# A change to a kernel

A Trainium2 kernel in raw Bass. Each change is traced through the code before it is run; then its result is given, and at the end why.

## The inputs

From the reference program:

~~~python
D_MODEL = 1024
BATCH = 1
SEQ = 512
DEPTH = 2
GRID_W = 64
CTX_LEN = 256
N_MOD = 6
LN_EPS = 1e-6
DEEPNORM_ALPHA = (2 * DEPTH) ** 0.25
DEEPNORM_BETA = (8 * DEPTH) ** -0.25
MLA_HEADS = 8
MLA_Q_RANK = 384
MLA_KV_RANK = 256
MLA_NOPE = 64
MLA_ROPE = 32
MLA_V = 64
MLA_SCALE = (MLA_NOPE + MLA_ROPE) ** -0.5
ROPE_BASE = 10000.0
ATTN_BLOCK = 128
GLA_HEADS = 4
GLA_DK = 64
GLA_DV = 128
GLA_GATE_RANK = 16
GLA_TAU = 16.0
GLA_CHUNK = 64
EV_WIDTHS = (MLA_Q_RANK, MLA_KV_RANK, MLA_ROPE,
             GLA_HEADS * GLA_DK, GLA_HEADS * GLA_DK, GLA_HEADS * GLA_DV, GLA_HEADS * GLA_DV,
             GLA_GATE_RANK, GLA_GATE_RANK)
EV_SPLITS = tuple(sum(EV_WIDTHS[:i + 1]) for i in range(len(EV_WIDTHS) - 1))
EV_IN = sum(EV_WIDTHS)
MIX_OUT = MLA_HEADS * MLA_V + GLA_HEADS * GLA_DV
RG_WIDTH = 1280
RG_BLOCKS = 10
RG_BW = RG_WIDTH // RG_BLOCKS
RG_CONV = 4
RG_CONV_LEFT = 2
RG_C = 8.0
PEER_HEADS = 8
PEER_NK = 128
PEER_N = PEER_NK * PEER_NK
PEER_TOPK = 16
~~~

The reference program's inputs, by name, type and shape:

~~~text
x: float32 [1, 512, 1024]
c: float32 [1, 1024]
ctx: float32 [1, 256, 1024]
c_ctx: float32 [1024]
mod_w: float32 [2, 1024, 6144]
mod_b: float32 [2, 6144]
ln_g: float32 [2, 2, 1024]
ln_b: float32 [2, 2, 1024]
ev_w_in: float32 [1, 1024, 2240]
ev_q_norm: float32 [1, 384]
ev_kv_norm: float32 [1, 256]
ev_w_uq: float32 [1, 384, 768]
ev_w_ukv: float32 [1, 256, 1024]
ev_gla_wa2: float32 [1, 2, 16, 256]
ev_gla_ba: float32 [1, 2, 256]
ev_gla_norm: float32 [1, 512]
ev_w_out: float32 [1, 1024, 1024]
od_w_in: float32 [1, 1024, 2560]
od_conv_w: float32 [1, 4, 1280]
od_conv_b: float32 [1, 1280]
od_gate_w: float32 [1, 2, 2, 10, 128, 128]
od_gate_b: float32 [1, 2, 2, 1280]
od_lambda: float32 [1, 2, 1280]
od_w_out: float32 [1, 1280, 1024]
peer_wq: float32 [2, 1024, 2048]
peer_k1: float32 [2, 128, 128]
peer_k2: float32 [2, 128, 128]
peer_u: float32 [2, 16384, 1024]
peer_v: float32 [2, 16384, 1024]
~~~

## The kernel

This version passes the check below. Parts that the changes do not touch are left out, as marked.

~~~python
from contextlib import ExitStack, contextmanager
from itertools import count
import numpy as np
import concourse.bass as bass
from concourse import mybir
F32 = mybir.dt.float32
F16 = mybir.dt.float16
I32 = mybir.dt.int32
U32 = mybir.dt.uint32
ALU = mybir.AluOpType
ACT = mybir.ActivationFunctionType
AX = mybir.AxisListType
P = 128
# ... lines 14 to 32 left out
PH, PK, PTOP = 8, 128, 16
# ... lines 34 to 42 left out
class InOrder:
# ... lines 44 to 47 left out
    def mark(self, ins):
        self.n += 1
        ins.then_inc(self.sem, 1)
    def wait(self):
        self.eng.wait_ge(self.sem, self.base + self.n)
    def __call__(self, ins):
        self.mark(ins)
        self.wait()
def row_to_all(ap_row, n):
    return ap_row.rearrange("(o n) -> o n", o=1).broadcast_to([P, n])
def modulation_vectors(nc, io, mods, ones, H, ident):
    LOADS = 2 * N_MOD
    with ExitStack() as c:
        sb = lambda n, s: c.enter_context(nc.sbuf_tensor(n, s, F32))
# ... lines 62 to 65 left out
        with signals(nc, "cond_in", "bias_in", "silu_done", "rows_done", "stored", "rows_in",
# ... lines 67 to 70 left out
            with nc.Block() as block:
                @block.sync
                def _(sp):
# ... lines 74 to 76 left out
                    sp.dma_start(rows[:, :], io["mod_b"].rearrange("(o n) -> o n", o=1).broadcast_to([2, LOADS * 1024])).then_inc(bias_in, 16)
# ... lines 78 to 107 left out
                def _(dve):
# ... lines 109 to 111 left out
                    with dve.Fori(0, LOADS // 3) as it:
                        for j in range(3):
                            dve.wait_ge(prod[j], it + 1)
                            piece = rows[:, bass.ds(it * 3072 + j * 1024, 1024)]
                            nc.vector.tensor_tensor(piece, piece, pm[j][0:2, :], ALU.add).then_inc(added[j], 1)
# ... lines 117 to 119 left out
def modulate_columns(nc, mods, H, hh, hl, ident, layer, shift, first_tile, tag):
    o_sh, o_sc = (layer * N_MOD + shift) * D, (layer * N_MOD + shift + 1) * D
    tiles = list(range(first_tile, TILES))
    with ExitStack() as c:
# ... lines 124 to 126 left out
        with signals(nc, "vec_in", "scaled", "modulated", "turned", "high_done", "low_done") as (
                vec_in, scaled, modulated, turned, high_done, low_done):
            with nc.Block() as block:
# ... lines 130 to 135 left out
                def _(dve):
# ... lines 137 to 141 left out
                    for i, t in enumerate(tiles):
# ... lines 143 to 145 left out
                        nc.vector.scalar_tensor_tensor(tmp[i % 2][:, :], vec[:, 2 * v + 1, :], 1.0, H[:, t, :],
                                                       ALU.add, ALU.mult).then_inc(scaled, 1)
                        dve.wait_ge(scaled, i + 1)
                        nc.vector.tensor_tensor(tmp[i % 2][:, :], tmp[i % 2][:, :], vec[:, 2 * v, :],
                                                ALU.add).then_inc(modulated, 1)
# ... lines 151 to 169 left out
def project_l0(nc, io, hh, hl, PT, V):
    with ExitStack() as c:
        sb = lambda n, s, d=F32: c.enter_context(nc.sbuf_tensor(n, s, d))
        w = [sb(f"pw{j}", [P, KD, P]) for j in range(2)]
        wh = [sb(f"pwh{j}", [P, KD, P], F16) for j in range(2)]
        wl = [sb(f"pwl{j}", [P, KD, P], F16) for j in range(2)]
        wv = sb("pwv", [P, KD, GH * GDV])
        vh = sb("pvh", [P, KD, GH * GDV], F16)
        vl = sb("pvl", [P, KD, GH * GDV], F16)
# ... lines 179 to 181 left out
        with signals(nc, "wv_in", "wv_high", "wv_cut", "v_prod", "v_copied", "w_in0", "w_in1", "w_cut", "prod", "copied",
                     "pown") as (wv_in, wv_high, wv_cut, v_prod, v_copied, w_in0, w_in1, w_cut, prod, copied, pown):
            w_in = (w_in0, w_in1)
            with nc.Block() as block:
# ... lines 186 to 192 left out
                def _(pool):
                    step = InOrder(pool, pown)
                    step(nc.gpsimd.memset(zero[:, :], 0.0))
                    zeros = zero[:, :].unsqueeze(2).broadcast_to([P, KD, P])
                    pool.sem_inc(w_cut, 2)
                    with pool.Fori(0, N_PROJ // 2) as it:
                        step.base, step.n = it * 2 + 1, 0
                        for j in range(2):
                            pool.wait_ge(w_in[j], it * 16 + 16)
                            pool.wait_ge(prod, it * 2 + (j + 1))
                            step(nc.gpsimd.tensor_tensor(wh[j][:, :, :], w[j][:, :, :], zeros, ALU.add))
# ... lines 204 to 244 left out
def latent_norms(nc, io, PT, ones):
    with ExitStack() as c:
        sb = lambda n, s: c.enter_context(nc.sbuf_tensor(n, s, F32))
# ... lines 248 to 254 left out
        with signals(nc, "ln_in", "squared", "summed", "rooted", "own", "eps_set") as (
                ln_in, squared, summed, rooted, own, eps_set):
            with nc.Block() as block:
# ... lines 258 to 278 left out
                def _(dve):
# ... lines 280 to 284 left out
                    step.mark(nc.vector.tensor_tensor(tmp[64:96, :], PT[96:128, C_MISC, :], cs[96:128, :], ALU.mult))
                    step(nc.vector.tensor_tensor(pe_rows, pe_rows, cs[64:96, :], ALU.mult))
                    step(nc.vector.tensor_tensor(pe_rows, pe_rows, tmp[64:96, :], ALU.add))
# ... lines 288 to 293 left out
def attention(nc, io, PT, MIX, ident):
    PAIRS = HEADS // 2
    with ExitStack() as c:
        sb = lambda n, s: c.enter_context(nc.sbuf_tensor(n, s, F32))
# ... lines 298 to 314 left out
        with signals(nc, *names) as (cs_in, w_in0, w_in1, proj_done, qkv_copied, roped, score, maxed, exped,
# ... lines 316 to 318 left out
            with nc.Block() as block:
# ... lines 320 to 379 left out
                def _(act):
# ... lines 381 to 384 left out
                    with act.Fori(0, PAIRS) as it:
                        for j in range(2):
# ... lines 387 to 391 left out
                            for i in range(TILES + 1):
                                if i < TILES:
# ... lines 394 to 396 left out
                                    nc.scalar.activation(prob[i % 2][:, 0:n], A[i % 2][:, 0:n], ACT.Exp, scale=MLA_SCALE,
                                                         bias=small[:, i % 2, 1:2], accum_out=small[:, i % 2, 2:3]).then_inc(exped, 1)
# ... lines 399 to 409 left out
                def _(dve):
# ... lines 411 to 414 left out
                    with dve.Fori(0, PAIRS) as it:
                        step.start(it, 28)
                        for j in range(2):
                            h6 = it * 12 + 6 * j
                            dve.wait_ge(proj_done, it * 2 + (j + 1))
                            step.mark(nc.vector.tensor_tensor(rot[64:96, 0, :], A[0][96:128, 0:TOK], cs[96:128, :], ALU.mult))
                            step(nc.vector.tensor_tensor(rot[64:96, 1, :], A[0][64:96, 0:TOK], cs[64:96, :], ALU.mult))
                            nc.vector.tensor_tensor(q[j][64:96, :], rot[64:96, 0, :], rot[64:96, 1, :], ALU.add).then_inc(roped, 1)
                            for i in range(TILES + 2):
                                if i < TILES:
                                    n = keys(i)
                                    dve.wait_ge(score, h6 + (i + 1))
                                    step(nc.vector.tensor_reduce(small[:, i % 2, 0:1], A[i % 2][:, 0:n], AX.X, ALU.max, negate=True))
# ... lines 428 to 448 left out
def gla_decays(nc, io, PT, p, g):
    LIM = 80.0 * TAU
    with ExitStack() as c:
        sb = lambda n, s: c.enter_context(nc.sbuf_tensor(f"{n}{p}", s, F32))
# ... lines 453 to 460 left out
        with signals(nc, "loaded", "reset_set", "z_prod", "z_read", "logs", "mid_diff", "cum_done", "total_diff", "exp_done",
                     "ex_used", "own", "aown") as (
                loaded, reset_set, z_prod, z_read, logs, mid_diff, cum_done, total_diff, exp_done, ex_used, own, aown):
            with nc.Block() as block:
# ... lines 465 to 505 left out
                def _(dve):
# ... lines 507 to 510 left out
                    step.mark(nc.vector.tensor_tensor_scan(cum[:, 0, :], reset[:, 0, :], z[:, 0, :], 0.0, ALU.mult, ALU.add))
                    step(nc.vector.tensor_tensor_scan(cum[:, 1, ::-1], reset[:, 1, ::-1], z[:, 1, ::-1], 0.0, ALU.mult, ALU.add))
                    for d in range(2):
                        cc = by_chunk(cum[:, d, :])
                        step.mark(nc.vector.tensor_tensor(by_chunk(z[:, d, :]), cc, cc[:, :, MID[d]:MID[d] + 1].broadcast_to([P, CHUNKS, CHUNK]), ALU.subtract))
                    step.wait()
                    nc.vector.tensor_scalar(z[:, :, :], z[:, :, :], LIM, -LIM, ALU.min, ALU.max).then_inc(mid_diff, 1)
                    for d in range(2):
                        cc = by_chunk(cum[:, d, :])
                        step.mark(nc.vector.tensor_tensor(by_chunk(az[:, d, :]), cc[:, :, LAST[d]:LAST[d] + 1].broadcast_to([P, CHUNKS, CHUNK]), cc, ALU.subtract))
                    step.wait()
                    nc.vector.memset(reset[0:1, 0, 0:1], 0.0).then_inc(total_diff, 1)
                    q, k = PT[:, C_GQ + p, :], PT[:, C_GK + p, :]
                    both = lambda a: a.unsqueeze(1).broadcast_to([a.shape[0], 2, TOK])
# ... lines 525 to 538 left out
def gla_states(nc, V, ident, p, g):
    with ExitStack() as c:
# ... lines 541 to 544 left out
        kw, S, dec = g["kw"], g["S"], g["dec"]
        with signals(nc, "turned", "copied", "update_done", "state_done", "own") as (turned, copied, update_done, state_done, own):
            with nc.Block() as block:
# ... lines 548 to 573 left out
                def _(dve):
                    step = InOrder(dve, own)
                    for d in range(2):
# ... lines 577 to 579 left out
                        for ch, nxt in zip(order[1:], order[2:]):
                            ins = nc.vector.scalar_tensor_tensor(S[:, d, nxt, :], S[:, d, ch, :], dec[:, d, ch:ch + 1], slot(ch),
                                                                 ALU.mult, ALU.add)
# ... lines 583 to 588 left out
        qe, ke, qs, S, sc = g["qe"], g["ke"], g["qs"], g["S"], g["sc"]
# ... lines 590 to 634 left out
        sb = lambda n, s: c.enter_context(nc.sbuf_tensor(n, s, F32))
# ... lines 636 to 675 left out
        sb = lambda n, s, d=F32: c.enter_context(nc.sbuf_tensor(n, s, d))
# ... lines 677 to 682 left out
             "S": sb("g_S", [P, 2, CHUNKS, GDV]),
# ... lines 684 to 703 left out
def project_and_norm(nc, io, mods, H, src, w_name, tiles, layer, which, tag, after=None, out=None):
# ... lines 705 to 711 left out
    with ExitStack() as c:
        sb = lambda n, s: c.enter_context(nc.sbuf_tensor(f"{tag}_{n}", s, F32))
# ... lines 714 to 724 left out
        with signals(nc, "mvec_in", "shifting", "modulated", "turned", "high_done", "low_done", "vec_in", "prod", "read", "var_done", "rooted", "eps_set", "scaled", "normed", "own", "pown", "stored",
                     *[f"w_in{k}" for k in range(nk)]) as (
                mvec_in, shifting, modulated, turned, high_done, low_done, vec_in, prod, read, var_done, rooted, eps_set, scaled, normed, own, pown, stored, *w_in):
            with nc.Block() as block:
# ... lines 729 to 785 left out
                def _(dve):
# ... lines 787 to 791 left out
                    def gather(i):
# ... lines 793 to 802 left out
                        step(nc.vector.scalar_tensor_tensor(yi[:, :], H[:, t, :], ALPHA, yi[:, :], ALU.mult, ALU.add))
                        for h in range(2):
                            step.mark(nc.vector.bn_stats(stats[:, i % YB, h, :], yi[:, h * 512:h * 512 + 512]))
                        step.wait()
# ... lines 807 to 812 left out
                    def modulate(i):
# ... lines 814 to 818 left out
                        nc.vector.scalar_tensor_tensor(tmp[i % 2][:, :], mvec[:, 2 * v + 1, :], 1.0, H[:, t, :],
                                                       ALU.add, ALU.mult).then_inc(shifting, 1)
                        dve.wait_ge(shifting, i + 1)
                        nc.vector.tensor_tensor(tmp[i % 2][:, :], tmp[i % 2][:, :], mvec[:, 2 * v, :], ALU.add).then_inc(modulated, 1)
# ... lines 823 to 836 left out
                def _(pool):
                    step = InOrder(pool, pown)
                    pool.wait_ge(vec_in, 64)
                    for i, t in enumerate(tiles):
                        pool.wait_ge(scaled, i + 1)
                        step(nc.gpsimd.tensor_tensor(y[i % YB][:, :], y[i % YB][:, :], vec[:, 2, :], ALU.mult))
                        nc.gpsimd.tensor_tensor(H[:, t, :], y[i % YB][:, :], vec[:, 3, :], ALU.add).then_inc(normed, 1)
def peer_scores(nc, io, hh, hl, scores, layer, first_tile):
    N = 2 * PH
# ... lines 846 to 848 left out
    with ExitStack() as c:
        w = [c.enter_context(nc.sbuf_tensor(f"sc_w{j}{layer}", [P, KD, P], F32)) for j in range(2)]
        wh = [c.enter_context(nc.sbuf_tensor(f"sc_wh{j}{layer}", [P, KD, P], F16)) for j in range(2)]
        wl = [c.enter_context(nc.sbuf_tensor(f"sc_wl{j}{layer}", [P, KD, P], F16)) for j in range(2)]
# ... lines 853 to 857 left out
        S = [c.enter_context(nc.psum_tensor(f"sc_S{j}{layer}", [P, 8, P], F32)) for j in range(2)]
        with signals(nc, "keys_in", "w_in0", "w_in1", "q_prod", "q_copied", "s_prod", "s_copied", "stored0", "stored1",
# ... lines 860 to 862 left out
            with nc.Block() as block:
# ... lines 864 to 871 left out
                def _(pool):
                    step = InOrder(pool, pown)
                    step(nc.gpsimd.memset(zero[:, :], 0.0))
                    zeros = zero[:, :].unsqueeze(2).broadcast_to([P, KD, P])
                    pool.sem_inc(w_cut, 2)
                    with pool.Fori(0, N // 2) as it:
                        step.base, step.n = it * 2 + 1, 0
                        for j in range(2):
                            pool.wait_ge(w_in[j], it * 16 + 16)
                            pool.wait_ge(q_prod, it * 2 + (j + 1))
                            step(nc.gpsimd.tensor_tensor(wh[j][:, :, :], w[j][:, :, :], zeros, ALU.add))
                            nc.gpsimd.tensor_tensor(wl[j][:, :, :], w[j][:, :, :], wh[j][:, :, :], ALU.subtract).then_inc(w_cut, 1)
                @block.tensor
                def _(pe):
                    pe.sem_inc(q_prod, 2)
                    pe.wait_ge(keys_in, 16)
                    with pe.Fori(0, N // 2) as it:
                        for j in range(2):
                            pe.wait_ge(w_cut, it * 2 + (j + 3))
                            pe.wait_ge(q_copied, it * 2 + (j + 1))
                            for a, n in spans:
                                for k in range(KD):
                                    for x, (lhs, rhs) in enumerate(three_products(wh, wl, hh, hl)):
                                        last = nc.tensor.matmul(Q[j][:, a:a + n], lhs[j][:, k, :], rhs[:, k, a:a + n],
                                                                start=(k == 0 and x == 0), stop=(k == KD - 1 and x == 2))
                            last.then_inc(q_prod, 1)
                        for j in range(2):
                            pe.wait_ge(q_copied, it * 2 + (j + 3))
                            pe.wait_ge(s_copied, it * 2 + (j + 1))
                            for t in range(nt):
                                last = nc.tensor.matmul(S[j][:, t, :], qT[j][:, t * P:t * P + P], keys[:, j, :], start=True, stop=True)
                            last.then_inc(s_prod, 1)
                @block.scalar
                def _(act):
                    dst = scores.rearrange("t p (h k) -> p t h k", h=N)
                    act.sem_inc(q_copied, 2)
                    act.sem_inc(s_prod, 2)
                    with act.Fori(0, N // 2) as it:
                        for j in range(2):
                            act.wait_ge(q_prod, it * 2 + (j + 3))
                            act.wait_ge(s_prod, it * 2 + (j + 1))
                            nc.scalar.activation(qT[j][:, 0:nt * P], Q[j][:, 0:nt * P], ACT.Copy).then_inc(q_copied, 1)
                        for j in range(2):
                            act.wait_ge(s_copied, it * 2 + (j + 3))
                            act.dma_start(dst[:, first_tile:TILES, bass.ds(it * 2 + j, 1), :].rearrange("p t o k -> p t (o k)"),
                                          so[j][:, :, :]).then_inc(stored[j], 16)
                    for j in range(2):
                        act.wait_ge(stored[j], 16 * PH + 16)
                @block.vector
                def _(dve):
                    dve.sem_inc(s_copied, 2)
                    for j in range(2):
                        dve.sem_inc(stored[j], 16)
                    with dve.Fori(0, PH) as h:
                        for j in range(2):
                            dve.wait_ge(s_prod, h * 2 + (j + 3))
                            dve.wait_ge(stored[j], h * 16 + 16)
                            nc.vector.tensor_copy(so[j][:, :, :], S[j][:, 0:nt, :]).then_inc(s_copied, 1)
RECTS = ((0, 1, 16), (1, 4, 8), (4, 8, 4), (8, 16, 1))
CAND = sum((a1 - a0) * nb for a0, a1, nb in RECTS)
def choose_and_activate(nc, io, ident, hh, hl, scores, gates, acts, layer, first_tile):
    c0 = first_tile * P
    NT = TOK - c0
    nt = NT // P
    spans = [(a, min(512, NT - a)) for a in range(0, NT, 512)]
    B = 8
    STEPS = P // B
    TURNS = 2
    E = STEPS // TURNS
    ahead, beside = (8, 6) if nt == TILES else (12, 8)
    CT = ahead + TURNS * beside
    tail = PCH - CT * nt
    PARTS = 4
    assert tail >= 2 * PARTS and tail % 2 == ahead % 4 == beside % 2 == 0
    with ExitStack() as c:
        sb = lambda n, s, d=F32: c.enter_context(nc.sbuf_tensor(f"ca_{n}{layer}", s, d))
        ur = [sb(f"ur{b}", [P, KD, P]) for b in range(2)]
        uh = [sb(f"uh{b}", [P, KD, P], F16) for b in range(2)]
        ul = [sb(f"ul{b}", [P, KD, P], F16) for b in range(2)]
        ga = [sb(f"ga{b}", [P, NT]) for b in range(2)]
        s = sb("s", [P, 2 * PH, P])
        s2 = sb("s2", [P, 2 * PH, P])
        top = sb("top", [P, PH, 2, PTOP])
        ti = sb("ti", [P, PH, 2, PTOP], U32)
        cand = sb("cand", [P, PH, CAND])
        cand2 = sb("cand2", [P, PH, CAND])
        tif = sb("tif", [P, PH, 2, PTOP])
# ... lines 959 to 968 stand in the diff
        sm = sb("sm", [P, PH, 2])
        tick = sb("tick", [1, 1])
        sel = sb("sel", [P, 3, PH, PTOP])
        iota32 = sb("iota32", [P, P])
        iota = sb("iota", [P, P], F16)
        cols = sb("cols", [P, 4, P])
        high = sb("high", [P, P], F16)
        cur = [sb(f"cur{j}", [P, 4, B]) for j in range(2)]
        hot = [sb(f"hot{j}", [P, B, 3, P], F16) for j in range(2)]
        stage = sb("stage", [P, P, P])
        A = [c.enter_context(nc.psum_tensor(f"ca_A{b}{layer}", [P, 1024], F32)) for b in range(2)]
        G = [c.enter_context(nc.psum_tensor(f"ca_G{j}{layer}", [P, B, P], F32)) for j in range(2)]
        T = G[0][:, 0:3, :]
        names = ("u_in0", "u_in1", "act_stored0", "act_stored1", "u_high", "u_cut", "first_done", "gelu_done", "iota_in", "score_in", "s_read",
                 "shifted", "exped", "chosen", "turned", "cols_done", "hot_done", "prod", "read", "gate_stored",
                 "own", "gown", "pown")
        with signals(nc, *names) as (
                u_in0, u_in1, act_stored0, act_stored1, u_high, u_cut, first_done, gelu_done, iota_in, score_in, s_read,
                shifted, exped, chosen, turned, cols_done, hot_done, prod, read, gate_stored, own, gown, pown):
            u_in, act_stored = (u_in0, u_in1), (act_stored0, act_stored1)
            u_src = io["peer_u"][layer]
            def schedule(eng, chunk, begin, midway, choose, step_of, store):
                def gates_of(n):
                    with eng.Fori(0, TURNS) as k:
                        done = 0
                        for e in range(E):
                            while done * E < beside * (e + 1):
                                chunk(n * (CT // 2) + k * (beside // 2) + (ahead // 2 + done // 2), done % 2)
                                done += 1
                            step_of(n, k, e)
                def choices_of(n, last):
                    for half in range(2):
                        if last is not None:
                            store(last, 2 * half)
                        with eng.Fori(0, ahead // 4) as k:
                            for j in range(2):
                                chunk(n * (CT // 2) + k + half * (ahead // 4), j)
                        if last is not None:
                            store(last, 2 * half + 1)
                        if half == 0:
                            midway(n)
                    choose(n)
                choices_of(0, None)
                with eng.Fori(0, nt - 1) as n:
                    begin(n)
                    gates_of(n)
                    choices_of(n + 1, n)
                gates_of(nt - 1)
                for x in range(tail):
                    if x % 2 == 0 and x // 2 < PARTS:
                        store(nt - 1, x // 2)
                    chunk((CT * nt + x) // 2, x % 2)
            with nc.Block() as block:
                @block.sync
                def _(sp):
                    sp.dma_start(iota32[:, :], io["iota"]).then_inc(iota_in, 16)
                    with sp.Fori(0, PCH // 2) as k:
                        for j in range(2):
                            sp.wait_ge(u_cut, k * 2 + (j + 1))
                            sp.dma_start(ur[j][:, :, :], u_src[bass.ds(k * 2 + j, 1)].rearrange("o p (k n) -> p (o k) n", k=KD)).then_inc(u_in[j], 16)
                @block.gpsimd
                def _(pool):
                    pool.sem_inc(u_cut, 2)
                    with pool.Fori(0, PCH // 2) as k:
                        for j in range(2):
                            pool.wait_ge(u_high, k * 2 + (j + 1))
                            pool.wait_ge(first_done, k * 2 + (j + 1))
                            nc.gpsimd.tensor_tensor(ul[j][:, :, :], ur[j][:, :, :], uh[j][:, :, :], ALU.subtract).then_inc(u_cut, 1)
                @block.tensor
                def _(pe):
                    def chunk(m, b):
                        pe.wait_ge(u_cut, m * 2 + (b + 3))
                        pe.wait_ge(gelu_done, m * 2 + (b + 1))
                        for k in range(KD):
                            for x, (lhs, rhs) in enumerate(three_products(uh, ul, hh, hl)):
                                for a, w in spans:
                                    last = nc.tensor.matmul(A[b][:, a:a + w], lhs[b][:, k, :], rhs[:, k, a:a + w],
                                                            start=(k == 0 and x == 0), stop=(k == KD - 1 and x == 2))
                        last.then_inc(first_done, 1)
                    def choose(n):
# ... lines 1049 to 1066 left out
                def _(act):
# ... lines 1068 to 1070 left out
                    def chunk(m, b):
                        if not (isinstance(m, int) and 2 * m + b == PCH - 1):
                            cast(m + b, 1 - b)
                        act.wait_ge(first_done, m * 2 + (b + 3))
                        act.wait_ge(act_stored[b], m * 16 + 16)
                        nc.scalar.activation(ga[b][:, :], A[b][:, 0:NT], ACT.Gelu).then_inc(gelu_done, 1)
                        act.wait_ge(gelu_done, m * 2 + (b + 3))
                        act.dma_start(acts[bass.ds(m * 2 + b, 1), :, 0:NT].rearrange("o p t -> p (o t)"), ga[b][:, :]).then_inc(act_stored[b], 16)
                    def load_scores(n):
                        act.wait_ge(s_read, n + 1)
                        act.dma_start(s[:, :, :], scores[bass.ds(n + (first_tile + 1), 1)].rearrange("o p (h k) -> p (o h) k", h=2 * PH)).then_inc(score_in, 16)
                    def exponentials(n):
                        act.wait_ge(shifted, n + 1)
                        nc.scalar.activation(ex[:, :, :], ex[:, :, :], ACT.Exp).then_inc(exped, 1)
                    def gate_step(n, k, e):
                        if e == 0:
                            act.wait_ge(gate_stored, n * (16 * PARTS) + 16)
                        act.wait_ge(prod, n * STEPS + k * E + (e + 3))
                        nc.scalar.activation(stage[:, :, bass.ds(k * (E * B) + e * B, B)], G[e % 2][:, :, :].rearrange("p x i -> p i x"),
                                             ACT.Copy).then_inc(read, 1)
                    def store(n, part):
                        act.wait_ge(read, n * STEPS + (STEPS + 2))
                        rows = slice(part * (P // PARTS), (part + 1) * (P // PARTS))
                        act.dma_start(gates[rows, :, bass.ds(n * P + c0, P)].rearrange("a b t -> b a t"), stage[:, rows, :]).then_inc(gate_stored, 16)
                    act.sem_inc(gelu_done, 2)
                    act.sem_inc(read, 2)
                    for b in range(2):
                        act.sem_inc(act_stored[b], 16)
                    act.sem_inc(gate_stored, 16)
                    act.dma_start(s[:, :, :], scores[first_tile].rearrange("p (h k) -> p h k", h=2 * PH)).then_inc(score_in, 16)
                    cast(0, 0)
                    schedule(act, chunk, load_scores, exponentials, lambda n: None, gate_step, store)
                    for b in range(2):
                        act.wait_ge(act_stored[b], 8 * PCH + 16)
                    act.wait_ge(gate_stored, 16 * PARTS * nt + 16)
                @block.vector
                def _(dve):
                    step = InOrder(dve, own)
                    gstep = InOrder(dve, gown)
                    def settle():
                        step.wait()
                        step.mark(nc.vector.memset(tick[:, :], 0.0))
                    def best16(src, rest, values, places):
                        n = len(src)
                        for x in range(n):
                            step.mark(nc.vector.max(values[x][:, 0:8], src[x]))
                        settle()
                        for x in range(n):
                            step.mark(nc.vector.max_index(places[x][:, 0:8], values[x][:, 0:8], src[x]))
                            step.mark(nc.vector.match_replace(rest[x], values[x][:, 0:8], src[x], -3.0e38))
                        settle()
                        for x in range(n):
                            step.mark(nc.vector.max(values[x][:, 8:16], rest[x]))
                        settle()
                        for x in range(n):
                            step.mark(nc.vector.max_index(places[x][:, 8:16], values[x][:, 8:16], rest[x]))
                        settle()
                    def choices(n):
                        step.start(n, CHOICE_STEPS)
                        dve.wait_ge(score_in, n * 16 + 16)
                        step.mark(nc.vector.memset(tick[:, :], 0.0))
                        rows = range(2 * PH)
                        best16([s[:, x, :] for x in rows], [s2[:, x, :] for x in rows],
                               [top[:, x // 2, x % 2, :] for x in rows], [ti[:, x // 2, x % 2, :] for x in rows])
                        dve.sem_inc(s_read, 1)
                        step.mark(nc.vector.tensor_scalar(tif[:, :, 0, :], ti[:, :, 0, :], float(PK), None, ALU.mult))
                        step(nc.vector.tensor_copy(tif[:, :, 1, :], ti[:, :, 1, :]))
                        at = 0
                        for a0, a1, nb in RECTS:
                            shape = [P, PH, a1 - a0, nb]
                            grid = lambda x: x[:, :, at:at + (a1 - a0) * nb].rearrange("p h (a b) -> p h a b", b=nb)
                            first = lambda x: x[:, :, 0, a0:a1].unsqueeze(3).broadcast_to(shape)
                            second = lambda x: x[:, :, 1, 0:nb].unsqueeze(2).broadcast_to(shape)
                            step.mark(nc.vector.tensor_tensor(grid(cand), first(top), second(top), ALU.add))
                            step.mark(nc.vector.tensor_tensor(grid(ci), first(tif), second(tif), ALU.add))
                            at += (a1 - a0) * nb
                        settle()
                        heads = range(PH)
                        best16([cand[:, h, :] for h in heads], [cand2[:, h, :] for h in heads],
                               [best[:, h, :] for h in heads], [pos[:, h, :] for h in heads])
# ... lines 1151 to 1166 stand in the diff
                        step(nc.vector.tensor_copy(sel[:, 0:2, :, :], whole[:, 1:3, :, :]))
                        dve.wait_ge(exped, n + 1)
                        step(nc.vector.tensor_reduce(sm[:, :, 0], ex[:, :, :], AX.X, ALU.add))
                        step(nc.vector.reciprocal(sm[:, :, 1], sm[:, :, 0]))
                        step(nc.vector.tensor_tensor(sel[:, 2, :, :], ex[:, :, :], sm[:, :, 1:2].broadcast_to([P, PH, PTOP]), ALU.mult))
                        dve.sem_inc(chosen, 1)
                        assert step.n == CHOICE_STEPS, step.n
                    dve.sem_inc(hot_done, 2)
                    dve.sem_inc(prod, 2)
                    dve.wait_ge(iota_in, 16)
                    gstep(nc.vector.tensor_copy(iota[:, :], iota32[:, :]))
                    def gates_of(n):
                        dve.wait_ge(turned, n + 1)
                        nc.vector.tensor_copy(cols[:, 0:3, :], T).then_inc(cols_done, 1)
                        dve.wait_ge(cols_done, n * 2 + 1)
                        gstep.base, gstep.n = n * (STEPS + 1) + 1, 0
                        gstep(nc.vector.tensor_copy(high[:, :], cols[:, 2, :]))
                        nc.vector.tensor_tensor(cols[:, 3, :], cols[:, 2, :], high[:, :], ALU.subtract).then_inc(cols_done, 1)
                        with dve.Fori(0, TURNS) as k:
                            gstep.base, gstep.n = n * (STEPS + 1) + k * E + 2, 0
                            for e in range(E):
                                j = e % 2
                                dve.wait_ge(prod, n * STEPS + k * E + (e + 1))
                                if e == 0:
                                    dve.wait_ge(cols_done, n * 2 + 2)
                                gstep(nc.vector.tensor_copy(cur[j][:, :, :], cols[:, :, bass.ds(k * (E * B) + e * B, B)]))
                                for x in range(B):
                                    w = lambda row: cur[j][:, row, x:x + 1]
                                    nc.vector.tensor_scalar(hot[j][:, x, 0, :], iota[:, :], w(0), None, ALU.is_equal)
                                    nc.vector.tensor_scalar(hot[j][:, x, 1, :], iota[:, :], w(1), w(2), ALU.is_equal, ALU.mult)
                                    last = nc.vector.tensor_scalar(hot[j][:, x, 2, :], iota[:, :], w(1), w(3), ALU.is_equal, ALU.mult)
                                last.then_inc(hot_done, 1)
                    choices(0)
                    with dve.Fori(0, nt - 1) as n:
# ... lines 1201 to 1207 stand in the diff
    GC = 4
    NG = PCH // GC
    pieces = [(t, h) for t in range(first_tile, TILES) for h in range(2)]
    NP = len(pieces)
    BANKS = 8
    assert 2 * NP % BANKS == 0
    with ExitStack() as c:
        sb = lambda n, s, d=F32: c.enter_context(nc.sbuf_tensor(f"ex_{n}{layer}", s, d))
        vr = [sb(f"vr{b}", [P, D]) for b in range(GC)]
        gr = [sb(f"gr{b}", [P, NT]) for b in range(GC)]
        ar = [sb(f"ar{b}", [P, NT]) for b in range(GC)]
        vh = [sb(f"vh{b}", [P, GC, D], F16) for b in range(2)]
        vl = [sb(f"vl{b}", [P, GC, D], F16) for b in range(2)]
        wh = [sb(f"wh{b}", [P, GC, NT], F16) for b in range(2)]
        wl = [sb(f"wl{b}", [P, GC, NT], F16) for b in range(2)]
        R = [c.enter_context(nc.psum_tensor(f"ex_R{b}{layer}", [P, 512], F32)) for b in range(BANKS)]
        names = ["second_done", "v_cut", "w_cut", "added", "cleared", "v_high", "w_high", "weighed"] + [f"{x}_in{b}" for x in "vga" for b in range(GC)]
        with signals(nc, *names) as sems:
            second_done, v_cut, w_cut, added, cleared, v_high, w_high, weighed = sems[:8]
            v_in, g_in, a_in = sems[8:12], sems[12:16], sems[16:20]
            v_src = io["peer_v"][layer]
            with nc.Block() as block:
                @block.sync
                def _(sp):
                    with sp.Fori(0, NG) as g:
                        for x in range(GC):
                            s = g * GC + x
                            sp.wait_ge(w_cut, s + 1)
                            sp.dma_start(gr[x][:, :], gates[bass.ds(s, 1), :, c0:TOK].rearrange("o p t -> p (o t)")).then_inc(g_in[x], 16)
                            sp.dma_start(ar[x][:, :], acts[bass.ds(s, 1), :, 0:NT].rearrange("o p t -> p (o t)")).then_inc(a_in[x], 16)
                            sp.wait_ge(v_cut, s + 1)
                            sp.dma_start(vr[x][:, :], v_src[bass.ds(s, 1)].rearrange("o p d -> p (o d)")).then_inc(v_in[x], 16)
                @block.gpsimd
                def _(pool):
                    pool.sem_inc(v_cut, 4)
                    with pool.Fori(0, NG // 2) as it:
                        for q in range(2):
                            for x in range(GC):
                                pool.wait_ge(v_high, it * (2 * GC) + GC * q + (x + 1))
                                pool.wait_ge(second_done, it * (2 * NP) + NP * (q + 1))
                                nc.gpsimd.tensor_tensor(vl[q][:, x, :], vr[x][:, :], vh[q][:, x, :], ALU.subtract).then_inc(v_cut, 1)
                @block.scalar
                def _(act):
                    with act.Fori(0, NG // 2) as it:
                        for q in range(2):
                            act.wait_ge(second_done, it * (2 * NP) + NP * (q + 1))
                            for x in range(GC):
                                act.wait_ge(v_in[x], it * 32 + (16 * q + 16))
                                nc.scalar.activation(vh[q][:, x, :], vr[x][:, :], ACT.Copy).then_inc(v_high, 1)
                                act.wait_ge(weighed, it * (2 * GC) + GC * q + (x + 1))
                                nc.scalar.activation(wh[q][:, x, :], ar[x][:, :], ACT.Copy).then_inc(w_high, 1)
                @block.tensor
                def _(pe):
                    pe.sem_inc(second_done, 2 * NP)
                    with pe.Fori(0, NG // 2) as it:
                        for q in range(2):
                            pe.wait_ge(v_cut, it * (2 * GC) + GC * (q + 1) + 4)
                            pe.wait_ge(w_cut, it * (2 * GC) + GC * (q + 1) + 4)
                            for y, (t, h) in enumerate(pieces):
                                pe.wait_ge(added, it * (2 * NP) + (NP * q + y + 1))
                                o = (t - first_tile) * P
                                for x in range(GC):
                                    for n, (lhs, rhs) in enumerate(three_products(wh, wl, vh, vl)):
                                        last = nc.tensor.matmul(R[(NP * q + y) % BANKS][:, :], lhs[q][:, x, o:o + P], rhs[q][:, x, h * 512:h * 512 + 512],
                                                                start=(x == 0 and n == 0), stop=(x == GC - 1 and n == 2))
                                last.then_inc(second_done, 1)
                @block.vector
                def _(dve):
                    def weights(g, q):
                        for x in range(GC):
                            dve.wait_ge(g_in[x], g * 16 + 16)
                            dve.wait_ge(a_in[x], g * 16 + 16)
                            nc.vector.tensor_tensor(ar[x][:, :], ar[x][:, :], gr[x][:, :], ALU.mult).then_inc(weighed, 1)
                        dve.wait_ge(second_done, g * NP + NP)
                        for x in range(GC):
                            dve.wait_ge(w_high, g * GC + (x + 1))
                            nc.vector.tensor_tensor(wl[q][:, x, :], ar[x][:, :], wh[q][:, x, :], ALU.subtract).then_inc(w_cut, 1)
                    def add(g, q):
                        dve.wait_ge(added, g * NP + BANKS)
                        for y, (t, h) in enumerate(pieces):
                            dve.wait_ge(second_done, g * NP + (2 * NP + y + 1))
                            part = ACC[:, t, h * 512:h * 512 + 512]
                            nc.vector.tensor_tensor(part, part, R[(NP * q + y) % BANKS][:, :], ALU.add).then_inc(added, 1)
# ... lines 1291 to 1295 left out
                    with dve.Fori(0, NG // 2 - 1) as it:
                        weights(it * 2 + 1, 1)
                        add(it * 2, 0)
                        weights(it * 2 + 2, 0)
                        add(it * 2 + 1, 1)
                    weights(NG - 1, 1)
                    add(NG - 2, 0)
                    add(NG - 1, 1)
def decay_rates(nc, io, rates):
    with ExitStack() as c:
        sb = lambda n: c.enter_context(nc.sbuf_tensor(f"dr_{n}", [P, RG_N, 2], F32))
        lam, x, s, u, p = (sb(n) for n in ("lam", "x", "s", "u", "p"))
        with signals(nc, "lam_in", "exped", "own", "aown") as (lam_in, exped, own, aown):
            with nc.Block() as block:
# ... lines 1310 to 1319 left out
                def _(dve):
# ... lines 1321 to 1323 left out
                    step(nc.vector.tensor_scalar(v(s), v(x), 2.0, None, ALU.add))
# ... lines 1325 to 1328 left out
                    for n in (15, 13, 11, 9, 7, 5, 3):
                        step(nc.vector.scalar_tensor_tensor(v(p), v(p), 1.0 / n, v(u), ALU.add, ALU.mult))
                    step(nc.vector.scalar_tensor_tensor(v(p), v(p), 1.0, v(s), ALU.add, ALU.mult))
                    step(nc.vector.tensor_scalar(v(s), v(lam), -1.0, 0.0, ALU.mult, ALU.max))
                    step(nc.vector.scalar_tensor_tensor(v(p), v(p), 2.0, v(s), ALU.mult, ALU.add))
# ... lines 1334 to 1336 left out
def rglru(nc, io, hh, hl, MIX, rates):
    ZC, ZX = RG_LEFT, RG_LEFT + CTX + (RG_CONV - 1 - RG_LEFT) + RG_LEFT
    ZN = ZX + SEQ + (RG_CONV - 1 - RG_LEFT)
    with ExitStack() as c:
        sb = lambda n, s: c.enter_context(nc.sbuf_tensor(f"rg_{n}", s, F32))
        wp = [sb(f"wp{j}", [P, 2, KD, P]) for j in range(2)]
        ph, pl = ([c.enter_context(nc.sbuf_tensor(f"rg_{n}{j}", [P, 2, KD, P], F16)) for j in range(2)] for n in ("ph", "pl"))
# ... lines 1344 to 1356 left out
        with signals(nc, "wp_in0", "wp_in1", "wg_in0", "wg_in1", "proj", "copied", "conv", "gate", "sig", "decayed",
# ... lines 1358 to 1371 left out
            with nc.Block() as block:
# ... lines 1373 to 1390 left out
                def _(pool):
                    step = InOrder(pool, pown)
                    step(nc.gpsimd.memset(zero[:, :], 0.0))
                    zeros = zero[:, :].unsqueeze(2).broadcast_to([P, KD, P])
                    pool.sem_inc(wp_cut, 2)
                    with pool.Fori(0, RG_N // 2) as it:
                        step.base, step.n = it * 4 + 1, 0
                        for j in range(2):
                            pool.wait_ge(wp_in[j], it * 16 + 16)
                            pool.wait_ge(branch_done, it * 2 + (j + 1))
                            for b in range(2):
                                step(nc.gpsimd.tensor_tensor(ph[j][:, b], wp[j][:, b], zeros, ALU.add))
                                ins = nc.gpsimd.tensor_tensor(pl[j][:, b], wp[j][:, b], ph[j][:, b], ALU.subtract)
# ... lines 1404 to 1435 left out
                def _(act):
                    step = InOrder(act, aown)
                    def near(m, j):
                        act.wait_ge(proj, m * 4 + (2 * j + 2))
                        step.mark(nc.scalar.activation(z[j][:, ZC:ZC + CTX], Z[:, 0:CTX], ACT.Copy))
# ... lines 1441 to 1465 left out
                def _(dve):
# ... lines 1467 to 1469 left out
                    def near(m, j):
# ... lines 1471 to 1476 left out
                        for o, s, n in segs:
                            s -= RG_LEFT
                            step.mark(nc.vector.tensor_scalar(cv[j][:, o:o + n], z[j][:, s:s + n], cn[j][:, 4:5], cn[j][:, 8:9],
                                                              ALU.mult, ALU.add))
                        for tap in range(1, RG_CONV):
                            step.wait()
                            for o, s, n in segs:
                                s += tap - RG_LEFT
                                ins = nc.vector.scalar_tensor_tensor(cv[j][:, o:o + n], z[j][:, s:s + n], cn[j][:, 4 + tap:5 + tap],
                                                                     cv[j][:, o:o + n], ALU.mult, ALU.add)
                                if tap < RG_CONV - 1 or o == 0:
                                    step.mark(ins)
                        ins.then_inc(conv, 1)
                        assert step.n == NEAR, step.n
                    def far(m, j, following):
# ... lines 1492 to 1495 left out
                        for d in range(2):
                            dve.wait_ge(sig, m * 8 + (4 * j + 2 * d + 3))
                            step.mark(nc.vector.tensor_tensor(i[j][d][:, :], i[j][d][:, :], cv[j][:, :], ALU.mult))
                        for d in range(2):
                            dve.wait_ge(decayed, m * 8 + (4 * j + 2 * d + 2))
                            step(nc.vector.tensor_tensor(a2[:, :], a[j][d][:, :], a[j][d][:, :], ALU.mult))
                            nc.vector.scalar_tensor_tensor(t[j][d][:, :], a2[:, :], 1.0, t[j][d][:, :], ALU.add, ALU.mult).then_inc(squared, 1)
                            dve.wait_ge(squared, m * 4 + (2 * j + d + 1))
                        for d in range(2):
                            dve.wait_ge(rooted, m * 4 + (2 * j + d + 1))
                            step(nc.vector.tensor_tensor(i[j][d][:, :], i[j][d][:, :], t[j][d][:, :], ALU.mult))
                            if d == 0:
                                step.mark(nc.vector.tensor_tensor_scan(h[0][:, :], a[j][0][:, :], i[j][0][:, :], 0.0, ALU.mult, ALU.add))
                            else:
                                back = lambda x, s, e: x[:, s:e][:, ::-1]
                                step(nc.vector.tensor_tensor_scan(back(h[1], 0, CTX), back(a[j][1], 0, CTX), back(i[j][1], 0, CTX), 0.0,
                                                                  ALU.mult, ALU.add))
                                step(nc.vector.tensor_tensor_scan(back(h[1], CTX, TOK), back(a[j][1], CTX, TOK), back(i[j][1], CTX, TOK),
                                                                  h[1][:, 0:1], ALU.mult, ALU.add))
                        step(nc.vector.tensor_tensor(h[0][:, CTX:TOK], h[0][:, CTX:TOK], h[1][:, CTX:TOK], ALU.add))
# ... lines 1516 to 1520 left out
                    step.mark(nc.vector.memset(z[0][:, :], 0.0))
                    step.mark(nc.vector.memset(z[1][:, :], 0.0))
# ... lines 1523 to 1526 left out
def peer(nc, io, mods, dram, H, hh, hl, ident, layer, first_tile, after=None, out=None):
# ... lines 1528 to 1533 left out
def build(nc, io, out):
    with ExitStack() as c:
        sb = lambda n, s: c.enter_context(nc.sbuf_tensor(n, s, F32))
# ... lines 1537 to 1539 left out
        hh, hl = (c.enter_context(nc.sbuf_tensor(n, [P, KD, TOK], F16)) for n in ("hh", "hl"))
        mods = nc.dram_tensor("mods", [2, 2 * N_MOD * D], F32, kind="Internal").ap()
        scores = nc.dram_tensor("scores", [TILES, P, 2 * PH * P], F32, kind="Internal").ap()
# ... lines 1543 to 1561 left out
def more_inputs(give, a, k_major, swap):
# ... lines 1563 to 1586 left out
    wq = a["peer_wq"].reshape(DEPTH, KD, P, 2 * PH, P)
    give("peer_wq", wq.transpose(0, 3, 2, 1, 4).reshape(DEPTH, 2 * PH, P, KD * P))
    give("peer_keys", np.stack([a["peer_k1"], a["peer_k2"]], axis=1).transpose(0, 3, 1, 2))
    give("iota", np.broadcast_to(np.arange(P, dtype=np.float32), (P, P)))
# ... lines 1591 to 1633 left out
~~~

## The check

Each version is built for the chip and then run in the instruction-level simulator with its race detector on. The run must end, and the outputs must be finite and agree with the reference within bounds. A version can fail by a data race, a semaphore race, a deadlock, NaN or inf, wrong values, a read of memory that it has not written, or a refusal by the build. The simulator fills memory that was never written with NaN and refuses most reads of bytes that still belong to an earlier tile.

## Change 1, to the kernel above

~~~diff
--- before.py
+++ after.py
@@ -959,10 +959,8 @@
         ci = sb("ci", [P, PH, CAND])
         best = sb("best", [P, PH, PTOP])
         pos = sb("pos", [P, PH, PTOP], U32)
-        posf = sb("posf", [P, PH, PTOP], F16)
-        HB = 4
-        eq = sb("eq", [P, HB, PTOP, CAND], F16)
-        mul = sb("mul", [P, HB, PTOP, CAND])
+        posf = sb("posf", [P, PH, PTOP])
+        match = sb("match", [P, PTOP, CAND])
         pick = sb("pick", [P, PH, PTOP])
         whole = sb("whole", [P, 3, PH, PTOP], I32)
         ex = sb("ex", [P, PH, PTOP])
@@ -1151,16 +1149,11 @@
                         nc.vector.tensor_tensor(ex[:, :, :], best[:, :, :], best[:, :, 0:1].broadcast_to([P, PH, PTOP]),
                                                 ALU.subtract).then_inc(shifted, 1)
                         step(nc.vector.tensor_copy(posf[:, :, :], pos[:, :, :]))
-                        for h0 in range(0, PH, HB):
-                            n16 = HB * PTOP
-                            flat = lambda x: x.rearrange("p h k -> p (h k)")
-                            step(nc.vector.tensor_tensor(eq[:, :, :, :].rearrange("p h k c -> p (h k) c"),
-                                                         iota[:, 0:CAND].unsqueeze(1).broadcast_to([P, n16, CAND]),
-                                                         flat(posf[:, h0:h0 + HB, :]).unsqueeze(2).broadcast_to([P, n16, CAND]), ALU.is_equal))
-                            step(nc.vector.tensor_tensor(mul[:, :, :, :], eq[:, :, :, :],
-                                                         ci[:, h0:h0 + HB, :].unsqueeze(2).broadcast_to([P, HB, PTOP, CAND]), ALU.mult))
-                            step(nc.vector.tensor_reduce(flat(pick[:, h0:h0 + HB, :]), mul[:, :, :, :].rearrange("p h k c -> p (h k) c"),
-                                                         AX.X, ALU.add))
+                        for h in range(PH):
+                            for k in range(PTOP):
+                                step.mark(nc.vector.scalar_tensor_tensor(match[:, k, :], iota[:, 0:CAND], posf[:, h, k:k + 1], ci[:, h, :],
+                                                                         ALU.is_equal, ALU.mult, accum_out=pick[:, h, k:k + 1]))
+                            step.wait()
                         step(nc.vector.tensor_copy(whole[:, 0, :, :], pick[:, :, :]))
                         step.mark(nc.vector.tensor_scalar(whole[:, 1, :, :], whole[:, 0, :, :], 7, None, ALU.logical_shift_right))
                         step(nc.vector.tensor_scalar(whole[:, 2, :, :], whole[:, 0, :, :], PK - 1, None, ALU.bitwise_and))
@@ -1201,7 +1194,7 @@
                         gates_of(n)
                         choices(n + 1)
                     gates_of(nt - 1)
-CHOICE_STEPS = 1 + (5 * 2 * PH + 4) + 2 + (2 * 4 + 1) + (5 * PH + 4) + 1 + 2 * 3 + 4 + 3
+CHOICE_STEPS = 1 + (5 * 2 * PH + 4) + 2 + (2 * 4 + 1) + (5 * PH + 4) + 1 + PH * PTOP + 4 + 3
 def combine_experts(nc, io, gates, acts, ACC, layer, first_tile):
     c0 = first_tile * P
     NT = TOK - c0
~~~

### Trace

1. Hunks in order.
 - Hunk 1, buffers: `posf` goes from F16 to F32 at `[P, PH, PTOP]`. `HB`, `eq` and `mul` go, and `match` `[P, PTOP, CAND]` F32 arrives.
 - Hunk 2, the position lookup in `choices(n)`: two rounds of three instructions become 8 x 16 `scalar_tensor_tensor` instructions with `accum_out` into `pick`. Each is marked on `own`, with one `step.wait()` per head.
 - Hunk 3, `CHOICE_STEPS`: the term `2 * 3` becomes `PH * PTOP`.

2. Space. `RECTS` gives CAND = 1*16 + 3*8 + 4*4 + 8*1 = 64. Per partition, `eq` was 4*16*64*2 = 8192 bytes, `mul` 16384 and `posf` 256. Now `match` is 16*64*4 = 4096 and `posf` 512. The footprint falls by 20224 bytes, so space cannot be the failure.

3. Names. Does anything printed still read `eq`, `mul`, `HB` or `flat`? `flat` and `n16` were local to the removed loop. The lines after it use `pick`, `whole`, `sel`, `ex` and `sm`. The printed parts of the other engines do not use the removed names; the middle of the tensor and scalar blocks is left out. `match` as a variable is legal Python. The loop variables `h` and `k` are local to `choices`, and nothing after them there reads an outer `h` or `k`; the `k` in `gates_of` is a separate local. Closed for the printed lines.

4. Operands of one new instruction, h = 3, k = 5. The output is `match[:, 5, :]`, `[P, 64]` F32. The first input is `iota[:, 0:CAND]`, `[P, 64]` F16. The scalar is `posf[:, 3, 5:6]`, `[P, 1]` F32. The second input is `ci[:, 3, :]`, `[P, 64]` F32. The accumulator is `pick[:, 3, 5:6]`, `[P, 1]` F32. Shapes agree, all lie in SBUF and all start at partition 0. Is a mixed F16 and F32 pair legal? Streams are converted to fp32 on load by the Trainium skill's VectorE page, and `hot` already compares F16 `iota` with F32 scalars. Since both tensor inputs start in quadrant 0, that page's hang condition for two SBUF inputs does not arise. There is only one pointer scalar, so no dtype pairing rule applies. The accumulator is F32, so nothing accumulates in low precision.

5. Values. `iota` holds 0..127, exact in F16. `posf` is a position 0..63 from `max_index`, exact in F32. For one k, exactly one c gives `is_equal` = 1, and multiplying by `ci[:, h, c]` leaves one nonzero candidate at most. `ci` is first*128 + second, at most 16383, exact in F32. The sum over 64 entries is therefore exactly `ci[h, pos]`, which the old multiply and reduce gave. Does the accumulator sum, rather than reduce by `op1` = mult? The Trainium skill does not state the reduction for `scalar_tensor_tensor`; a product would give 0 for every pick. On ScalarE the skill says that the accumulator adds along the free dimension, and `attention` uses `accum_out` that way, but that is another engine. The VectorE form remains a residual risk on this point; a sum is the natural reading of a separate `accum_out` after two operations both spent elementwise.

6. Who writes the inputs before the first read? `iota` is written by `gstep(nc.vector.tensor_copy(iota[:, :], iota32[:, :]))`, which waits on `gown` before `choices(0)` is called. `ci` comes from marked `tensor_tensor` instructions followed by `settle()`, whose `step.wait()` covers all earlier marks. `posf` comes from `step(nc.vector.tensor_copy(posf...))`, and `step` is mark plus wait, so the pointer scalar is not read stale. The skill warns that a same-engine read after write needs a semaphore; this wait is it.

7. Writes among the 128 instructions. In head 0, k = 0..15 write sixteen disjoint `match` rows and sixteen disjoint words of `pick`, so the marks without waits between them overlap nowhere. After k = 15 comes `step.wait()`. Head 1 rewrites `match[:, 0, :]`, the same bytes as head 0, but after that wait. A middle trip, head 4, and the last, head 7, are the same. Nothing reads `match`. The accumulator itself: by the VectorE page such an instruction is a main part plus an accumulator read, and the next main part is queued behind that read, so each sum is likely read before the next instruction begins in the stream. The increment belongs to the whole instruction.

8. Readers and later trips. `step(nc.vector.tensor_copy(whole[:, 0, :, :], pick[:, :, :]))` follows the h = 7 wait, so all 128 words of `pick` have landed. In the next `choices(n + 1)`, `posf` and `pick` are rewritten after many `step` waits, and the previous reads of both were waited on in the same semaphore. `ex` and `shifted` are untouched: `exponentials` on ScalarE reads `ex` after `shifted`, and no new instruction touches `ex`.

9. Count for `assert step.n == CHOICE_STEPS, step.n`. The opening memset gives 1. `best16` on 16 rows gives 16 + 1 + 32 + 1 + 16 + 1 + 16 + 1 = 84. `tif` gives 2. Four rectangles give 8, plus 1 from `settle`. `best16` on 8 heads gives 8 + 1 + 16 + 1 + 8 + 1 + 8 + 1 = 44. `posf` gives 1, the new loop 128, `whole` and `sel` 4, the tail 3. The total is 276. The constant is 1 + 84 + 2 + 9 + 44 + 1 + 128 + 4 + 3 = 276. They agree; `step.wait()` adds no mark, and the `shifted` instruction is not counted.

10. Semaphore base. `step.start(n, CHOICE_STEPS)` takes the same constant, so trip 0 runs values 1..276 and trip 1 starts from 276. The body of `start` is left out; it receives the per-trip size. In head 0 the posf mark brings the count to 1 + 84 + 2 + 9 + 44 + 1 = 141, and the wait after head 0 is for 157, after head 7 for 269. Only VectorE increments `own` in the printed lines, so no other increment can satisfy these waits. The removed waits went with the removed `eq`, `mul` and `pick` producers; nothing else rested on them.

11. Deadlock. No new wait crosses engines. VectorE still raises `s_read`, `shifted` and `chosen` once per trip, in the same order against the other engines' waits. More time spent in the lookup delays others without creating a cycle.

12. Weighing. No fault was found in space, dtype, order or count. The riskiest new access is the unwaited run of `match` and `pick` writes, closed by disjoint k slices and the `step.wait()` after each head. What remains open is only the reduction meaning of `accum_out` on this instruction. The forecast is a pass.

Verdict before the run: it passes the check (chance of passing: 88 in 100).

### Result

The version passed the check. It also gave the right result on a Trainium2 chip.

## Why change 1 passed

A near version failed with a data race:

~~~text
RaceCondition: Single-core race (core 0)
WRITE(ca_match0) without proper synchronization with prior op WRITE(ca_match0) which is DVE instruction #685, but this WRITE is only synchronized with DVE instructions through #684.
[cut]
~~~

From that version to this one:

~~~diff
--- before.py
+++ after.py
@@ -1154,5 +1154,5 @@
                                 step.mark(nc.vector.scalar_tensor_tensor(match[:, k, :], iota[:, 0:CAND], posf[:, h, k:k + 1], ci[:, h, :],
                                                                          ALU.is_equal, ALU.mult, accum_out=pick[:, h, k:k + 1]))
-                        step.wait()
+                            step.wait()
                         step(nc.vector.tensor_copy(whole[:, 0, :, :], pick[:, :, :]))
                         step.mark(nc.vector.tensor_scalar(whole[:, 1, :, :], whole[:, 0, :, :], 7, None, ALU.logical_shift_right))
~~~

The easiest place to break was the reuse of `match` from one head to the next. `match` is `[P, PTOP, CAND]`, so the sixteen instructions of one head write disjoint rows `match[:, k, :]` and disjoint words of `pick`, and they need no wait among themselves. The next head writes the same sixteen rows again. The `step.wait()` inside the `for h` loop orders those two rounds: it waits on `own` for every mark made so far.

In the near version that `step.wait()` stands one level further out and runs once, after all eight heads. Its run stopped with a WRITE of `ca_match0` against an earlier WRITE of `ca_match0`, DVE instruction #685, while the later write was "only synchronized with DVE instructions through #684". The message does not name the source line of either write; likely they are head 0, k = 0 and head 1, k = 0, the first pair to share a row.

The message shows the rule for VectorE: two writes of the same bytes on that engine count as a race unless a wait that covers the first, or an explicit drain, lies between them. `match` is never read, so the wait serves the output rows alone at each head boundary; after the last head it also covers the read of `pick` into `whole`.

The trace in hindsight. The forecast was right. Step 7 decided it: disjoint rows within a head, and the wait before head 1 rewrites `match[:, 0, :]`. Recounted: CAND = 64, the footprint falls by 20224 bytes, and both the marks and `CHOICE_STEPS` come to 276, with waits for 157 and 269 in trip 0. The result settles the doubt of step 5: `accum_out` on this instruction gives the sum. Step 5 guessed at that, and steps 3 and 10 rested partly on left-out lines, the body of `start` among them.

To carry over. When a scratch output is reused across an unrolled loop on one VectorE queue, find the first pair of instructions that write the same bytes and check that a semaphore wait that covers the first, or an explicit drain, lies between them, even if nothing reads the scratch.
